# A change to a kernel

A Trainium2 kernel in raw Bass. Each change is traced through the code before it is run; then its result is given, and at the end why.

## The inputs

From the reference program:

~~~python
D_MODEL = 1024
BATCH = 1
SEQ = 2048
DEPTH = 1
DEC_BATCH = 8
DEC_SEQ = 8
PAST_LEN = 2048
PAGE_SIZE = 128
HEAD_DIM = 64
MIX_WIDTH = D_MODEL
A_WIDTH = 3 * MIX_WIDTH // 8
A_HEADS = A_WIDTH // HEAD_DIM
B_WIDTH = 3 * MIX_WIDTH // 8
B_HEADS = B_WIDTH // HEAD_DIM
B_KV_HEADS = B_HEADS // 3
B_KV_WIDTH = B_KV_HEADS * HEAD_DIM
C_WIDTH = MIX_WIDTH - A_WIDTH - B_WIDTH
A_PATTERNS = ((128, 1), (512, 4), (2048, 16))
A_MAX_WINDOW = 2048
B_WINDOW = 128
CONV_WIDTH = 3
FF_DIM = 4 * D_MODEL
NUM_BUCKETS = 32
MAX_DISTANCE = 2048
BLOCK = 128
EPS = 1e-6
SCALE = 1.0 / math.sqrt(HEAD_DIM)
_IN_SIZES = (A_WIDTH, A_WIDTH, A_WIDTH, B_WIDTH, B_KV_WIDTH, B_KV_WIDTH, C_WIDTH, C_WIDTH, C_WIDTH)
IN_WIDTH = sum(_IN_SIZES)
IN_SPLITS = tuple(int(s) for s in np.cumsum(_IN_SIZES)[:-1])
kernel_name = 'hybrid_dilated_swa_conv_decoder_step'
_drawn_inputs = setup_inputs
def setup_inputs(seed: int = 0) -> dict:
    key = jax.random.key(seed)
    ks = jax.random.split(key, 20)
    f32 = jnp.float32
    buf_a = min(A_MAX_WINDOW, PAST_LEN)
    buf_b = min(B_WINDOW, PAST_LEN)
    def nrm(k, shape, s=1.0):
        return s * jax.random.normal(k, shape, f32)
    return {
        'x_prompt': nrm(ks[0], (BATCH, SEQ, D_MODEL)),
        'x_sample': nrm(ks[1], (DEC_BATCH, DEC_SEQ, D_MODEL)),
        'cache_a_k': nrm(ks[2], (DEPTH, DEC_BATCH, buf_a, A_HEADS, HEAD_DIM)),
        'cache_a_v': nrm(ks[3], (DEPTH, DEC_BATCH, buf_a, A_HEADS, HEAD_DIM)),
        'cache_b_k': nrm(ks[4], (DEPTH, DEC_BATCH, buf_b, B_KV_HEADS, HEAD_DIM)),
        'cache_b_v': nrm(ks[5], (DEPTH, DEC_BATCH, buf_b, B_KV_HEADS, HEAD_DIM)),
        'state_conv': nrm(ks[6], (DEPTH, DEC_BATCH, CONV_WIDTH - 1, C_WIDTH)),
        'w_in': nrm(ks[7], (DEPTH, D_MODEL, IN_WIDTH), D_MODEL ** -0.5),
        'w_out': nrm(ks[8], (DEPTH, MIX_WIDTH, D_MODEL), MIX_WIDTH ** -0.5),
        'conv_w': nrm(ks[9], (DEPTH, CONV_WIDTH, C_WIDTH), 0.5),
        'b_sinks': nrm(ks[10], (DEPTH, B_HEADS)),
        'rel_bias': nrm(ks[11], (NUM_BUCKETS, A_HEADS + B_HEADS), 0.5),
        'g_mix_pre': 1.0 + nrm(ks[12], (DEPTH, D_MODEL), 0.1),
        'g_mix_post': 1.0 + nrm(ks[13], (DEPTH, D_MODEL), 0.1),
        'w_up': nrm(ks[14], (DEPTH, D_MODEL, FF_DIM), D_MODEL ** -0.5),
        'w_down': nrm(ks[15], (DEPTH, FF_DIM, D_MODEL), FF_DIM ** -0.5),
        'g_mlp_pre': 1.0 + nrm(ks[16], (DEPTH, D_MODEL), 0.1),
        'g_mlp_post': 1.0 + nrm(ks[17], (DEPTH, D_MODEL), 0.1),
    }
def setup_inputs(seed=0):
    import zlib
    import numpy as np
    out = dict(_drawn_inputs(seed))
    spreads = {}
    factors = {}
    for name, (base, spread) in spreads.items():
        noise = np.random.default_rng([zlib.crc32(name.encode()), seed]).standard_normal(out[name].shape)
        drawn = base * np.exp(spread * noise) if base else spread * noise
        out[name] = __import__('jax').numpy.asarray(drawn.astype(out[name].dtype))
    for name, factor in factors.items():
        out[name] = (out[name] * factor).astype(out[name].dtype)
    return out
~~~

## The kernel

This version passes the check below. Parts that the changes do not touch are left out, as marked.

~~~python
from contextlib import ExitStack
import math
import numpy as np
import concourse.bass as bass
from concourse import mybir
F32 = mybir.dt.float32
F32R = mybir.dt.float32r
ALU = mybir.AluOpType
ACT = mybir.ActivationFunctionType
AX = mybir.AxisListType.X
P = 128
D = 1024
SEQ = 2048
DEC_B, DEC_T = 8, 8
DEC = DEC_B * DEC_T
TOK = SEQ + DEC
TILES = SEQ // P
HD = 64
AH, BH, KVH = 6, 6, 2
AW = AH * HD
BW = BH * HD
KVW = KVH * HD
CW = D - AW - BW
PAST = 2048
BWIN = 128
IN_W = 3 * AW + BW + 2 * KVW + 3 * CW
FBLK = IN_W // P
DBLK = D // P
FF = 4 * D
EPS = 1e-6
SCALE = HD ** -0.5
MASKED = -1e30
BUCKETS = 32
AQ0, AK0, AV0, BQ0, BK0, BV0, CB0, CC0, CX0 = 0, 3, 6, 9, 12, 13, 14, 16, 18
GRP = 352
NGRP = TOK // GRP
assert NGRP * GRP == TOK
def apart(engine):
    engine.nop(nofuse=True)
def f32(ap):
# ... lines 41 to 47 stand in the diff
    def __exit__(self, *exc):
        self.ctx.__exit__(*exc)
        if self.within is None:
            self.nc.clear_and_free_semaphores(self.semaphores)
            self.nc.all_engine_barrier()
    def sb(self, name, shape, dt=F32):
        return self.ctx.enter_context(self.nc.sbuf_tensor(f"{self.name}_{name}", shape, dt))
    def banks(self, name, n):
        return [self.ctx.enter_context(self.nc.psum_tensor(f"{self.name}_{name}{i}", [P, 512], F32)) for i in range(n)]
    def sem(self, name):
        self.semaphores.append(self.nc.alloc_semaphore(f"{self.name}_{name}"))
        return self.semaphores[-1]
# ... lines 60 to 66 stand in the diff
    frm = cache[:, DEC_T * width:].rearrange("b (x n) -> b x n", x=pieces)
    to = out[:, 0:(rows - DEC_T) * width].rearrange("b (x n) -> b x n", x=pieces)
    engine.dma_start(to[b], frm[b]).then_inc(done, 16)
REACH = PAST + 2 * DEC_T
NEAR_COLS = 3 * P
NEAR_FIRST = P - 1
FAR_COLS = 5 * P
FAR_FIRST = P - 1
PART_W = HD + 2
def project(nc, d):
    ORDER = (CC0, CX0, CB0, CC0 + 1, CX0 + 1, CB0 + 1, BK0, BV0, AK0, AK0 + 1, AK0 + 2, AV0, AV0 + 1, AV0 + 2,
             BQ0, BQ0 + 1, BQ0 + 2, AQ0, AQ0 + 1, AQ0 + 2)
    KV_FIRST, KV_BLOCKS = 6, 8
    COLS = ((0, 424), (424, 424), (848, 424), (1272, 424), (1696, 416))
    NG = len(COLS)
    XT = TILES + 1
    X_SLOTS = 8
    SPREAD = 4
    NSPREAD = -(-XT // SPREAD)
    ROWS = 4
    SOURCES = ([("far_exact", c, min(512, REACH - c)) for c in range(0, REACH, 512)] + [("near", 0, NEAR_COLS)] +
               [("far", c, FAR_COLS // 2) for c in (0, FAR_COLS // 2)])
    NCHUNK = len(SOURCES)
    assert sorted(ORDER) == list(range(FBLK)) and COLS[-1][0] + COLS[-1][1] == TOK
    def rows_of(t):
        return DEC if t == TILES else P
    EARLY = 3
    EARLY_TILES = EARLY * SPREAD
    def squared_by_act(t):
        return t % 2 == 0 and t < EARLY_TILES
    def squares_before(t):
        return sum(squared_by_act(y) == squared_by_act(t) for y in range(t))
    ACT_SQUARES = sum(squared_by_act(t) for t in range(XT))
    def spread_chunk(c):
        return (c * SPREAD * P, SPREAD * P) if c < NSPREAD - 1 else (SEQ, DEC)
# ... lines 102 to 124 left out
    with Phase(nc, "pj") as ph:
# ... lines 126 to 208 left out
        block = ph.block()
# ... lines 210 to 236 left out
        @block.sync
# ... lines 238 to 291 left out
        @block.gpsimd
# ... lines 293 to 311 left out
        @block.tensor
# ... lines 313 to 416 left out
        @block.scalar
# ... lines 418 to 513 left out
        @block.vector
        def _(dve):
# ... lines 516 to 530 left out
            def invert(stage, first, last):
                dve.wait_ge(rms_ready, stage + 1)
                nc.vector.reciprocal(rstd[:, first:last], rms[:, first:last]).then_inc(rstd_ready, 1)
                dve.wait_ge(rstd_ready, stage + 1)
                dve.wait_ge(turned_ready, 2 * last)
                for c in range(first // SPREAD, -(-last // SPREAD)):
                    n = spread_chunk(c)[1]
                    m = min(n, P)
                    to = diag[0:m, c * SPREAD * P:c * SPREAD * P + n].rearrange("p (t m) -> p t m", m=m)
                    shape = [m, n // m, m]
                    by = rstd[0:m, c * SPREAD:c * SPREAD + n // m].unsqueeze(2).to_broadcast(shape)
                    nc.vector.tensor_tensor(to, ident[0:m, 0:m].unsqueeze(1).to_broadcast(shape), by, ALU.mult).then_inc(diag_ready, 1)
# ... lines 543 to 567 left out
            def whole(i):
# ... lines 569 to 571 left out
            def convolve(i):
                c = ORDER[i] - CX0
                cc, cx = proj[:, (i - 1) % 2, :], proj[:, i % 2, :]
                whole(i)
# ... lines 576 to 597 left out
            def gate(i):
                c = ORDER[i] - CB0
                whole(i)
                dve.wait_ge(conv_step, 9 * (c + 1))
                nc.vector.tensor_tensor(conv, conv, proj[:, i % 2, :], ALU.mult).then_inc(conv_done, 1)
            for t in range(XT):
# ... lines 604 to 608 left out
                if t == EARLY_TILES:
                    invert(0, 0, EARLY_TILES)
            invert(1, EARLY_TILES, XT)
# ... lines 612 to 638 left out
def attend(nc, d, keep, early):
# ... lines 640 to 651 left out
    JOBS = [(t, "near") if part == 0 else (t, "far") for t in range(len(HEADS))
            for part in range(2 if HEADS[t][0] == "a" else 1)]
    def part_row(j):
        t, what = JOBS[j]
        kind, h = HEADS[t]
        return 2 * AH + h if kind == "b" else (h if what == "near" else AH + h)
    def near_tile(i):
        lo = max(i - 1, 0)
        keys = slice(lo * P, (i + 1) * P)
        return dict(out=i, queries=slice(i * P, (i + 1) * P), keys=keys, n=(i + 1 - lo) * P, values=range(lo, i + 1))
    def far_tile(g, r):
        at = r * GROUPS * P
        return dict(out=4 * g + r, queries=slice(at + g * P, at + (g + 1) * P), keys=slice(at, at + (g + 1) * P), n=(g + 1) * P,
                    values=[4 * b + r for b in range(g + 1)])
    NEAR_UNITS = [[near_tile(2 * i), near_tile(2 * i + 1)] for i in range(TILES // 2)]
    FAR_UNITS = ([[far_tile(0, r) for r in range(4)]] + [[far_tile(1, r), far_tile(1, r + 1)] for r in (0, 2)] +
                 [[far_tile(g, r)] for g in (2, 3) for r in range(4)])
    UNITS = [(j, u) for j in range(len(JOBS)) for u in (NEAR_UNITS if JOBS[j][1] == "near" else FAR_UNITS)]
    NU = len(UNITS)
    assert all(sum(t["n"] for t in u) <= 512 for _, u in UNITS)
    def units_through_job(j):
        return sum(len(NEAR_UNITS if JOBS[x][1] == "near" else FAR_UNITS) for x in range(j + 1))
    def units_through_head(t):
        return units_through_job(max(j for j in range(len(JOBS)) if JOBS[j][0] == t))
    def units_through_set(k):
        return units_through_head(heads_through_set(k) - 1)
    def far_jobs_before(j):
        return sum(JOBS[x][1] == "far" for x in range(j))
    TILES_THROUGH = [sum(len(u) for _, u in UNITS[:n + 1]) for n in range(NU)]
    RAWS = [(what, t) for t in range(len(HEADS)) for what in (("k", "q") if starts_set(t) else ("q",))]
    RAW = 3
    START = 4 * P
    PIECES = [(x, c) for c in (slice(0, START), slice(START, SEQ)) for x in range(2)]
    def splits_through(x):
        return x + 3
# ... lines 687 to 693 stand in the diff
        k_hi = ph.sb("k_hi", [P, 2, SEQ], F32R)
        k_lo = ph.sb("k_lo", [P, 2, SEQ], F32R)
        q2_far = ph.sb("q2_far", [P, SEQ], F32R)
        k_hi_far = ph.sb("k_hi_far", [P, SEQ], F32R)
        k_lo_far = ph.sb("k_lo_far", [P, SEQ], F32R)
        STAGE = STAGES * TILES * (VW + 1)
        stage = early.space("hx", 0, (STAGES, TILES, VW + 1))
        bias_near = early.space("hx", STAGE, (2, 2 * P))
        v_near = [early.space("hx", STAGE + 4 * P, (TILES, VW)), ph.sb("v_near", [P, TILES, VW])]
        v_far = [ph.sb(f"v_far{x}", [P, TILES, VW]) for x in range(2)]
        bias_far = early.space("y", (PROBS + TURNED) * 512, (2, 4 * P))
        first = ph.sb("first", [P, 1 + BH])
        prob = early.space("y", 0, (PROBS, 512))
        p_t = early.space("y", PROBS * 512, (TURNED, 512))
        bias_rows = early.space("part", 0, (PAST + DEC_T,))[0:QH, :]
        score_ps = ph.banks("score", S_BANKS)
        turn_ps = ph.banks("turn", T_BANKS)
        o_ps = ph.banks("o", O_BANKS)
        sink_in = ph.sem("sink_in")
        first_ready = ph.sem("first_ready")
        ones_ready = ph.sem("ones_ready")
        raw_in = ph.sems("raw_in", RAW)
        raw_used = ph.sem("raw_used")
        far_ready = ph.sem("far_ready")
        start_in = ph.sems("start_in", len(PIECES))
        hi_ready = ph.sem("hi_ready")
        near_in = ph.sems("near_in", 2)
        far_in = ph.sems("far_in", 2)
        bias_near_in = ph.sems("bias_near_in", 2)
        bias_far_in = ph.sems("bias_far_in", 2)
        scored = ph.sem("scored")
        biased = ph.sem("biased")
        exped = ph.sem("exped")
        turned = ph.sem("turned")
        t_copied = ph.sem("t_copied")
        weighed = ph.sem("weighed")
        o_copied = ph.sem("o_copied")
        stored = early.stored
        cache_out = ph.sem("cache_out")
        pt_rows = d["pt"].rearrange("f p t -> (f p) t")
        PW = 3 * AH * (VW + 1)
        block = ph.block()
        @block.sync
        def _(sp):
# ... lines 738 to 753 left out
            def load_values(k):
                kind, h = SETS[k]
                if k >= 2:
                    sp.wait_ge(weighed, units_through_set(k - 2))
# ... lines 758 to 776 left out
            def store(j):
                t, what = JOBS[j]
                sp.wait_ge(o_copied, units_through_job(j))
# ... lines 780 to 789 left out
                    load_raw(RAWS.index((what, t)))
            def load_rest(t):
                load_bias(t)
                if starts_set(t):
                    load_values(set_of(t))
            load_raws(0)
            load_bias(0)
            sp.dma_start(ident[:], d["c_ident"]).then_inc(early.ident_in, 16)
            for x in range(2):
                load_raw(x, 1)
            load_values(0)
            load_raws(1)
            load_rest(1)
            load_raws(2)
            for j in range(len(JOBS)):
                t = JOBS[j][0]
                if j and JOBS[j - 1][0] != t:
                    if t + 1 < len(HEADS):
                        load_rest(t + 1)
                    if t + 2 < len(HEADS):
                        load_raws(t + 2)
                if j:
                    store(j - 1)
                    if j == 1:
                        load_decode_masks(sp, d, keep)
                    if 2 <= j < 2 + DEC_T:
                        load_decode_bias(sp, d, keep, bias_rows, j - 2)
                    if j == 2 + DEC_T:
                        load_decode_keys(sp, d, keep, 0)
                    if j == 4 + DEC_T:
                        load_decode_keys(sp, d, keep, 1)
                    if j == len(JOBS) - 2:
                        sp.wait_ge(raw_used, splits_through(len(RAWS) - 1))
                        load_decode_values(sp, d, early.first_values(), 0, keep.v_first_in)
                    if j <= DEC_B:
# ... lines 825 to 831 stand in the diff
        def _(pool):
            for x in range(2):
                nc.gpsimd.memset(v_near[x][:, :, HD:VW], 1.0).then_inc(ones_ready, 1)
                nc.gpsimd.memset(v_far[x][:, :, HD:VW], 1.0).then_inc(ones_ready, 1)
            nc.gpsimd.memset(keep.own[:], 0.0).then_inc(keep.masks_zeroed, 1)
            nc.gpsimd.memset(keep.pick[:], 0.0).then_inc(keep.masks_zeroed, 1)
            def split(x):
                what, t = RAWS[x]
                pool.wait_ge(raw_in[x % RAW], 32 * ((x + 1) // RAW if x % RAW < 2 else x // RAW + 1))
                from_raw = raw[:, x % RAW, :]
                if what == "q":
                    if t >= 2:
                        pool.wait_ge(scored, units_through_head(t - 2))
                    nc.gpsimd.tensor_copy(q2[:, t % 2, :], from_raw).then_inc(hi_ready, 1)
                    pool.wait_ge(hi_ready, splits_through(x))
                    nc.gpsimd.tensor_tensor(q2[HD:P, t % 2, :], raw[HD:P, x % RAW, :], f32(q2[HD:P, t % 2, :]),
                                            ALU.subtract).then_inc(raw_used, 1)
                    pool.wait_ge(raw_used, splits_through(x))
                else:
                    k = set_of(t)
                    if k >= 2:
                        pool.wait_ge(scored, units_through_set(k - 2))
                    nc.gpsimd.tensor_copy(k_hi[:, k % 2, :], from_raw).then_inc(hi_ready, 1)
                    pool.wait_ge(hi_ready, splits_through(x))
                    nc.gpsimd.tensor_tensor(k_lo[:, k % 2, :], from_raw, f32(k_hi[:, k % 2, :]),
                                            ALU.subtract).then_inc(raw_used, 1)
            def regroup(t):
                k = set_of(t)
                j = JOBS.index((t, "far"))
                if t > BH:
                    pool.wait_ge(scored, units_through_job(j - 2))
                for x, (to, frm) in enumerate(((q2_far, q2[:, t % 2, :]), (k_hi_far, k_hi[:, k % 2, :]), (k_lo_far, k_lo[:, k % 2, :]))):
                    if x == 0:
                        pool.wait_ge(raw_used, splits_through(RAWS.index(("q", t))))
                    nc.gpsimd.tensor_copy(to[:, :].rearrange("p (r n) -> p r n", r=RES),
# ... lines 867 to 874 left out
        @block.tensor
        def _(pe):
# ... lines 877 to 893 left out
                for tile in tiles:
                    out = score_ps[n % S_BANKS][:, at:at + tile["n"]]
                    q, hi, lo = ((q2[:, t % 2, :], k_hi[:, k % 2, :], k_lo[:, k % 2, :]) if what == "near" else
                                 (q2_far, k_hi_far, k_lo_far))
                    pe.matmul(out, q[:, tile["queries"]], hi[:, tile["keys"]], start=True, stop=False)
                    last = pe.matmul(out, q[:, tile["queries"]], lo[:, tile["keys"]], start=False, stop=True)
                    at += tile["n"]
                last.then_inc(scored, 1)
            def turn(n):
                tiles = UNITS[n][1]
                if n == 0:
                    pe.wait_ge(early.ident_in, 16)
                pe.wait_ge(exped, n + 1)
                if n >= T_BANKS:
                    pe.wait_ge(t_copied, n - T_BANKS + 1)
                for c in range(0, sum(tile["n"] for tile in tiles), P):
                    last = pe.transpose(turn_ps[n % T_BANKS][:, c:c + P], prob[:, n % PROBS, c:c + P], ident[:])
                last.then_inc(turned, 1)
            def weigh(n):
                j, tiles = UNITS[n]
                t, what = JOBS[j]
                k = set_of(t)
                v = v_near if what == "near" else v_far
                if n == 0 or UNITS[n - 1][0] != j:
                    if what == "near":
                        pe.wait_ge(near_in[k % 2], 16 * (k // 2 + 1))
                    else:
                        pe.wait_ge(far_in[k % 2], 16 * GROUPS * (k // 2 + 1 - KVH // 2))
                pe.wait_ge(t_copied, n + 1)
                if n >= O_BANKS:
                    pe.wait_ge(o_copied, n - O_BANKS + 1)
                c = 0
                for i, tile in enumerate(tiles):
                    for b in tile["values"]:
                        last = pe.matmul(o_ps[n % O_BANKS][:, i * VW:(i + 1) * VW], p_t[:, n % TURNED, c:c + P], v[k % 2][:, b, :],
                                         start=(b == tile["values"][0]), stop=(b == tile["values"][-1]))
                        c += P
                last.then_inc(weighed, 1)
            pe.wait_ge(ones_ready, 4)
            for n in range(NU + 3):
                if n < NU:
                    score(n)
                if 0 <= n - 2 < NU:
                    turn(n - 2)
                if 0 <= n - 3 < NU:
                    weigh(n - 3)
        @block.scalar
        def _(act):
            act.dma_start(first[:, 1:], d["b_sinks"].partition_broadcast(P)).then_inc(sink_in, 16)
            for i, (x, c) in enumerate(PIECES):
                act.wait_ge(start_in[i], 32)
                nc.scalar.copy((k_hi, q2)[x][:, 0, c], raw[:, x, c]).then_inc(hi_ready, 1)
            def exp(n):
                j, tiles = UNITS[n]
                act.wait_ge(biased, TILES_THROUGH[n])
                at = 0
                for tile in tiles:
                    row = prob[:, n % PROBS, at:at + tile["n"]]
                    last = nc.scalar.activation(row, row, ACT.Exp, bias=stage[:, j % STAGES, tile["out"], VW:VW + 1], scale=-1.0)
                    at += tile["n"]
                last.then_inc(exped, 1)
            def copy_turned(n):
                c = sum(tile["n"] for tile in UNITS[n][1])
                act.wait_ge(turned, n + 1)
                if n >= TURNED:
                    act.wait_ge(weighed, n - TURNED + 1)
                nc.scalar.copy(p_t[:, n % TURNED, 0:c], turn_ps[n % T_BANKS][:, 0:c]).then_inc(t_copied, 1)
            for n in range(NU + 2):
                if 0 <= n - 1 < NU:
                    exp(n - 1)
                if 0 <= n - 2 < NU:
                    copy_turned(n - 2)
        @block.vector
        def _(dve):
            nc.vector.memset(first[:, 0:1], -MASKED).then_inc(first_ready, 1)
            dve.wait_ge(sink_in, 16)
# ... lines 970 to 1004 left out
            def copy_out(n):
                j, tiles = UNITS[n]
                o = tiles[0]["out"]
                dve.wait_ge(weighed, n + 1)
                m = len(tiles)
                nc.vector.tensor_copy(stage[:, j % STAGES, o:o + m, 0:VW],
                                      o_ps[n % O_BANKS][:, 0:m * VW].rearrange("p (m e) -> p m e", e=VW)).then_inc(o_copied, 1)
            for n in range(NU + 4):
                if 0 <= n - 4 < NU:
                    copy_out(n - 4)
                if n < NU:
# ... lines 1016 to 1024 left out
class MergeInputs:
    def __init__(self, ph):
        self.phase = ph
# ... lines 1028 to 1133 left out
def out_and_mlp(nc, d, early):
# ... lines 1135 to 1197 left out
    UNITS = [step for step in STEPS if step[0] in ("op", "up", "down")]
    NU = len(UNITS)
# ... lines 1200 to 1225 left out
    def merge_at(step, phase):
# ... lines 1227 to 1229 left out
        for half in range(2):
            if i == 3 * half + phase:
# ... lines 1232 to 1251 left out
    with Phase(nc, "ml", early.phase) as ph:
# ... lines 1253 to 1300 left out
        cache_out = ph.sem("cache_out")
# ... lines 1302 to 1308 left out
        block = ph.block()
# ... lines 1310 to 1349 left out
                frm = d["x1"][row:row + m, :]
            engine.dma_start(res[0:m, u % 2, :], frm).then_inc(res_in[u % 2], 16)
        def store_y(engine, g, j):
            t0, m = tiles(g)[j]
            row = SPANS[g][0] + t0
            engine.wait_ge(res_used, RES.index(("x1", g, j)) + 1)
            engine.dma_start(y_s if row == SEQ else y_p[row:row + m, :], y[0:m, j, :]).then_inc(y_out, 16)
        @block.sync
        def _(sp):
            def load_raw(n):
                kind, g, part, i = UNITS[n]
                if n // 2 >= RAW:
                    sp.wait_ge(w_lo_ready, n + 2 - 2 * RAW)
                at, landed = raw[:, n // 2 % RAW, :], raw_in[n // 2 % RAW]
                if kind == "up":
                    sp.dma_start(at.rearrange("p (k m) -> p k m", m=2 * P), up_v[(part * PF + i) // 2]).then_inc(landed, 16)
                    return
                half, k = divmod(i, PD)
                cols = slice(half * HALF, (half + 1) * HALF)
                frm = out_v[k // 2] if kind == "op" else down_v[(part * PD + k) // 2]
                sp.dma_start(at.rearrange("p (k c) -> p k c", c=HALF), frm[:, :, cols]).then_inc(landed, 16)
            load_part(sp, d, early, MERGED_EARLY)
            load_part(sp, d, early, MERGED_EARLY + 1)
            load_convs(sp, 1)
            for n in range(2 * RAW, NU, 2):
                load_raw(n)
                if n == 8:
                    sp.dma_start(gain_post[:], d["g_mix_post"].partition_broadcast(P)).then_inc(gain_in, 16)
                    sp.dma_start(gain_pre[:], d["g_mlp_pre"].partition_broadcast(P)).then_inc(gain_in, 16)
                if n == 16:
                    sp.dma_start(gain[:], d["g_mlp_post"].partition_broadcast(P)).then_inc(const_in, 16)
            for j in CLOSING_ORDER[0:2]:
                load_res(sp, "x1", NG - 1, j)
            for place, j in enumerate(CLOSING_ORDER):
                store_y(sp, NG - 1, j)
                if place + 2 < MT:
                    load_res(sp, "x1", NG - 1, CLOSING_ORDER[place + 2])
            sp.wait_ge(y_out, 16 * tile_of(NG, 0))
        @block.gpsimd
        def _(pool):
            def combine(t):
                if t >= 2 * PROMPT_TILES:
                    pool.wait_ge(filled, turns_through(("h", t // PROMPT_TILES - 1, 0, t % PROMPT_TILES)))
                merge_combine(pool, nc, early, t)
            def add_residual(what, g, j):
                u, m = RES.index((what, g, j)), tiles(g)[j][1]
                at = (mixed(g) if what == "x" else y)[0:m, j, :]
                pool.wait_ge(scaled, u + 1)
                pool.wait_ge(res_in[u % 2], 16 * (u // 2 + 1))
                nc.gpsimd.tensor_tensor(at, at, res[0:m, u % 2, :], ALU.add).then_inc(res_used, 1)
            def split_lo(n):
                pool.wait_ge(w_hi_ready, n + 1)
                nc.gpsimd.tensor_tensor(split_of(w_lo, n), raw_of(n), f32(split_of(w_hi, n)),
                                        ALU.subtract).then_inc(w_lo_ready, 1)
            def low(step):
                kind, g, part, i = step
                for c, (c0, m) in enumerate(chunks(g)):
                    z = FIRST_Z[step] + c
                    pool.wait_ge(a_hi_done, z + 1)
                    prompt = min(m, GT - DEC - c0)
                    last = nc.gpsimd.tensor_tensor(a_lo[:, i, c0:c0 + prompt], a[:, z % 2, 0:prompt],
                                                   f32(a_hi[:, i, c0:c0 + prompt]), ALU.subtract)
                    if prompt < m:
                        last = nc.gpsimd.tensor_tensor(a_hi[:, i, GT:], a[:, z % 2, prompt:m],
                                                       f32(a_hi[:, i, c0 + prompt:c0 + m]), ALU.subtract)
                    last.then_inc(a_lo_done, 1)
            for n in range(AHEAD):
                split_lo(n)
            for n in range(NU):
                step = UNITS[n]
                if n + AHEAD < NU:
                    split_lo(n + AHEAD)
                if step[0] == "up":
                    low(step)
                if step in CHAIN and CHAIN[step][1] < len(tiles(CHAIN[step][0])):
                    add_residual("x", *CHAIN[step])
# ... lines 1426 to 1433 left out
                if merge_at(step, 4) is not None:
                    combine(merge_at(step, 4))
                if merge_at(step, 0) is not None:
                    merge_difference(pool, nc, early, merge_at(step, 0))
                if merge_at(step, 2) is not None:
                    merge_denominators(pool, nc, early, merge_at(step, 2))
        @block.tensor
        def _(pe):
# ... lines 1442 to 1499 left out
            def down_tile(n, j):
# ... lines 1501 to 1509 left out
                for b in range(DF):
# ... lines 1511 to 1519 left out
                    for p, w in ((act_hi, hi), (act_hi, lo), (act_lo, hi)):
                        last = pe.matmul(out, p[:, f, t0:t0 + m], w[:, b, :], start=(f == 0 and p is act_hi and w is hi),
                                         stop=(f == PF - 1 and p is act_lo))
                if k0 == PD - 1:
                    last.then_inc(y_done, 1)
                elif n < NU - CLOSING and j == len(tiles(g)) - 1:
                    last.then_inc(down_used, 1)
            def products_by_tile():
                first, second, third = range(NU - CLOSING, NU)
# ... lines 1529 to 1542 left out
            for step in STEPS:
# ... lines 1544 to 1550 left out
                elif step[0] in ("op", "down"):
                    if n < NU - CLOSING:
# ... lines 1553 to 1555 left out
        @block.scalar
        def _(act):
# ... lines 1558 to 1643 left out
            for step in STEPS:
# ... lines 1645 to 1651 left out
                else:
                    if n + AHEAD < NU:
# ... lines 1654 to 1666 left out
                    if merge_at(step, 1) is not None:
# ... lines 1668 to 1680 left out
                    if kind == "up" and i == 3:
                        b = g * PARTS + part
                        cache, out = ((d["cache_a_k"], d["o_a_k_s"]), (d["cache_a_v"], d["o_a_v_s"]))[b // DEC_B]
                        copy_cache(act, cache, out, b % DEC_B, 160, cache_out)
# ... lines 1685 to 1688 left out
            act.wait_ge(cache_out, 16 * DEC_B * 2)
        @block.vector
        def _(dve):
# ... lines 1692 to 1805 left out
            for step in STEPS:
# ... lines 1807 to 1813 left out
                else:
# ... lines 1815 to 1825 left out
                    if merge_at(step, 0) is not None:
# ... lines 1827 to 1831 left out
                    if merge_at(step, 3) is not None:
# ... lines 1833 to 1884 left out
def load_decode_bias(sp, d, keep, bias_rows, q):
    rows = slice(q * AH, (q + 1) * AH)
    near = AH * NEAR_COLS + 2 * P - 1 - BWIN - q
    sp.dma_start(bias_rows[rows, :], bass.AP(d["source"].tensor, DEC_T - 1 - q, [[REACH, AH], [1, PAST + DEC_T]])).then_inc(keep.const_in, 16)
    sp.dma_start(keep.bias[rows, A_KEYS:A_KEYS + DEC_T],
                 bass.AP(d["source_near"].tensor, near + BWIN, [[NEAR_COLS, BH], [1, DEC_T]])).then_inc(keep.const_in, 16)
    sp.dma_start(keep.bias[rows, A_KEYS + DEC_T:],
                 bass.AP(d["source_near"].tensor, near, [[NEAR_COLS, BH], [1, BWIN]])).then_inc(keep.const_in, 16)
    sp.dma_start(keep.sink[rows, :], d["b_sinks"].rearrange("l h -> h l")).then_inc(keep.const_in, 16)
def place_decode_bias(dve, nc, keep, bias_rows):
    dve.wait_ge(keep.const_in, 16 * CONST_LOADS)
    far = bias_rows[:, 0:PAST - NEAR].rearrange("p (g r) -> p g r", r=16)[:, :, 0:DEC_T]
    nc.vector.tensor_scalar(keep.minus_sink[:], keep.sink[:], -1.0, None, ALU.mult).then_inc(keep.bias_ready, 1)
    nc.vector.tensor_copy(keep.bias[LEFT, 0:FAR_T * P].rearrange("p (g r) -> p g r", r=DEC_T), far).then_inc(keep.bias_ready, 1)
    nc.vector.tensor_copy(keep.bias[LEFT, FAR_T * P:A_KEYS], bias_rows[:, PAST - NEAR:]).then_inc(keep.bias_ready, 1)
    dve.wait_ge(keep.bias_ready, 3)
    nc.vector.tensor_copy(keep.bias[RIGHT, 512:A_KEYS], keep.bias[LEFT, 512:A_KEYS]).then_inc(keep.bias_ready, 1)
def load_decode_keys(sp, d, keep, b):
    s = b % 2
    flat = d["cache_a_k"].rearrange("l b t h e -> (l b) t (h e)")[b]
    new = d["kv"][SEQ:, :].rearrange("(b t) c -> b t c", t=DEC_T)[b]
    for t in range(FAR_T):
        far = flat[t * 2 * P:(t + 1) * 2 * P, :].rearrange("(g r) c -> g r c", r=16)[:, 0:DEC_T, :]
        sp.dma_start(keep.k[:, s, t, :], far).then_inc(keep.k_in[s], 16)
    sp.dma_start(keep.k[:, s, FAR_T:, :], flat[PAST - NEAR:, :].rearrange("(t p) c -> p t c", p=P)).then_inc(keep.k_in[s], 16)
    sp.dma_start(keep.kb[:, s, :], d["cache_b_k"].rearrange("l b t h e -> (l b) t (h e)")[b]).then_inc(keep.k_in[s], 16)
    sp.dma_start(keep.k_new[:, s, 0:AW], new[:, 0:AW]).then_inc(keep.k_in[s], 16)
    sp.dma_start(keep.k_new[:, s, AW:], new[:, 2 * AW:2 * AW + KVW]).then_inc(keep.k_in[s], 16)
def decode(nc, d, keep, early):
    QUADS = [range(0, 4), range(4, 8), range(8, KT)]
    TURNS = [(0, 0), (1, 0), (0, 1), (1, 1), (0, 2), (1, 2), (3, 0), (2, 0), (2, 1), (2, 2)]
    NX = len(TURNS)
    CHUNKS = 4
    CHUNK_COLS = ((0, 512), (512, 512), (1024, A_KEYS - 1024), (A_KEYS, B_KEYS))
    CHUNK_SIDE = (LEFT, RIGHT, RIGHT, LEFT)
    CHUNK_BANK = (0, 0, 1, 1)
# ... lines 1921 to 1927 stand in the diff
        v_new = ph.sb("v_new", [P, 2, AW + KVW])
        k_t = ph.sb("k_t", [P, KEYS, 512])
        prob = ph.sb("prob", [QH, 2, A_KEYS + B_KEYS + 1])
        low = ph.sb("low", [QH, 2, CHUNKS])
        least = ph.sb("least", [QH, 2])
        total = ph.sb("total", [P, 2, 2])
        inverse = ph.sb("inverse", [P, 2])
        picked_by = ph.sb("picked_by", [P, 2, DEC_T])
        p_t = ph.sb("p_t", [P, KT + 2, SIDE])
        o = ph.sb("o", [P, 2, AH * HD])
        rows = [ph.sb("rows", [DEC_T, AW + BW]), early.hx[0:DEC_T, PROMPT_TILES, 0:AW + BW]]
        kt_ps = ph.banks("kt", TURNED)
        s_ps = ph.banks("s", 2)
        pt_ps = ph.banks("pt", 1)[0]
        o_ps = ph.banks("o", 1)[0]
        misc_ps = ph.banks("misc", 1)[0]
        zeroed = ph.sem("zeroed")
        q_zeroed = ph.sem("q_zeroed")
        q_placed = ph.sem("q_placed")
        v_in = ph.sems("v_in", 2)
        v_new_in = ph.sems("v_new_in", 2)
        kt_ready = ph.sem("kt_ready")
        kt_copied = ph.sem("kt_copied")
        scored = ph.sem("scored")
        biased = ph.sem("biased")
        least_ready = ph.sem("least_ready")
        sink_placed = ph.sem("sink_placed")
        exped = ph.sem("exped")
        pt_ready = ph.sem("pt_ready")
        pt_copied = ph.sem("pt_copied")
        weighed = ph.sem("weighed")
        norm_step = ph.sem("norm_step")
        o_masked = ph.sem("o_masked")
        picked = ph.sem("picked")
        rows_copied = ph.sem("rows_copied")
        rows_out = [ph.sem("rows_out"), early.rows_out]
        ZEROED = 4
        NORM = 4
        block = ph.block()
        def turn_cols(x):
            return CHUNK_COLS[TURNS[x][0]][1]
        def merged_at(x):
            return {0: (0, 1), 1: (2,), 2: (3,), 3: (4,), 4: (5,)}.get(x, ())
        @block.sync
        def _(sp):
            def load_keys(b):
                if b >= 2:
                    sp.wait_ge(kt_ready, NX * (b - 1))
                load_decode_keys(sp, d, keep, b)
            for b in range(2, DEC_B):
                load_keys(b)
                if b == 2:
                    for done, stores in zip(early.stored, early.stores):
                        sp.wait_ge(done, 16 * stores)
                for t in merged_at(b - 2):
                    load_part(sp, d, early, t)
            sp.wait_ge(weighed, 2)
            for n in range(0, 2 * RAW_SLOTS, 2):
                load_out_weights(sp, d, early, n)
            for j in range(PROMPT_TILES):
                load_conv(sp, d, early, 0, j, j * P, P)
        @block.gpsimd
        def _(pool):
            nc.gpsimd.memset(v_new[:], 0.0).then_inc(zeroed, 1)
            nc.gpsimd.memset(p_t[:], 0.0).then_inc(zeroed, 1)
            nc.gpsimd.memset(o[:], 0.0).then_inc(zeroed, 1)
            nc.gpsimd.memset(total[:], 1.0).then_inc(zeroed, 1)
            def load_values(b):
                s = b % 2
                new = d["kv"][SEQ:, :].rearrange("(b t) c -> b t c", t=DEC_T)[b]
                if b >= 3:
                    pool.wait_ge(weighed, 2 * (b - 1))
                if b:
                    load_decode_values(pool, d, v[:, s, :], b, v_in[s])
                if b == 2:
                    pool.wait_ge(weighed, 2)
                pool.dma_start(v_new[0:DEC_T, s, 0:AW], new[:, AW:2 * AW]).then_inc(v_new_in[s], 16)
                pool.dma_start(v_new[DEC_T:2 * DEC_T, s, AW:], new[:, 2 * AW + KVW:]).then_inc(v_new_in[s], 16)
            pool.wait_ge(zeroed, ZEROED)
            for b in range(DEC_B + 2):
                if b < DEC_B:
                    load_values(b)
                for t in merged_at(b - 5):
                    merge_combine(pool, nc, early, t)
                for t in merged_at(b - 4):
                    merge_denominators(pool, nc, early, t)
                for t in merged_at(b - 3):
                    merge_difference(pool, nc, early, t)
        @block.tensor
        def _(pe):
            def turn_keys(b, x):
                s, n = b % 2, NX * b + x
                if x == 0:
                    pe.wait_ge(keep.k_in[s], 16 * KEY_LOADS * (b // 2 + 1))
                if n >= TURNED:
                    pe.wait_ge(kt_copied, n - TURNED + 1)
                out = kt_ps[n % TURNED]
                chunk, pair = TURNS[x]
                if chunk == 3:
                    pe.transpose(out[:, 0:DEC_T], keep.k_new[:, s, AW:], ident[0:DEC_T, 0:DEC_T])
                    last = pe.transpose(out[:, DEC_T:B_KEYS], keep.kb[:, s, :], ident[:])
# ... lines 2029 to 2061 left out
            def weigh(b):
# ... lines 2063 to 2079 left out
                pe.matmul(o_ps[left, a], p_t[:, TILE_NEW, :], v_new[:, s, a], start=False, stop=True).then_inc(weighed, 1)
                pe.matmul(o_ps[right, kv], p_t[:, TILE_NEW, :], v_new[:, s, kv], start=True, stop=False)
                pe.matmul(o_ps[right, kv], p_t[:, TILE_B, :], values[:, KT * AW:], start=False, stop=True).then_inc(weighed, 1)
# ... lines 2083 to 2106 left out
        @block.scalar
        def _(act):
# ... lines 2109 to 2128 left out
            def copy_probs(b):
                act.wait_ge(pt_ready, 2 * b + 1)
                if b:
                    act.wait_ge(weighed, 2 * b)
# ... lines 2133 to 2159 left out
        @block.vector
        def _(dve):
# ... lines 2162 to 2180 left out
                start = keep.minus_sink[:, 0:1] if i == 3 else -MASKED
                nc.vector.tensor_tensor_reduce(prob[:, s, c0:c0 + m], s_ps[CHUNK_BANK[i]][side, 0:m], keep.bias[side, c0:c0 + m], -1.0,
                                               start, ALU.add, ALU.min, low[:, s, i:i + 1]).then_inc(biased, 1)
            def lowest(b):
                dve.wait_ge(biased, CHUNKS * b + 4)
                nc.vector.tensor_reduce(least[:, b % 2:b % 2 + 1], low[:, b % 2, 0:3], AX, ALU.min).then_inc(least_ready, 1)
            def invert(b):
                s, at = b % 2, NORM * b
                dve.wait_ge(exped, 2 * (b + 1))
                nc.vector.tensor_copy(total[RIGHT, s, :], total[LEFT, s, :]).then_inc(norm_step, 1)
                dve.wait_ge(norm_step, at + 1)
                nc.vector.reciprocal(inverse[BOTH, :], total[BOTH, s, :]).then_inc(norm_step, 1)
                dve.wait_ge(norm_step, at + 2)
                if b:
                    dve.wait_ge(picked, 2 * b)
                for i in range(2):
                    nc.vector.tensor_scalar(picked_by[BOTH, i, :], keep.pick[BOTH, :], inverse[BOTH, i:i + 1], None, ALU.mult).then_inc(norm_step, 1)
            def mask(b):
                if b:
                    dve.wait_ge(picked, 2 * b)
                dve.wait_ge(weighed, 2 * (b + 1))
                nc.vector.tensor_tensor(o[BOTH, 0, :], o_ps[BOTH, 0:AW], keep.own[BOTH, :, :].rearrange("p h e -> p (h e)"), ALU.mult).then_inc(o_masked, 1)
                heads = o[RIGHT, 1, :].rearrange("p (h e) -> p h e", h=BH)
                for kv in range(KVH):
                    src = o_ps[RIGHT, AW + kv * HD:AW + (kv + 1) * HD].unsqueeze(1).to_broadcast([QH, 3, HD])
                    nc.vector.tensor_tensor(heads[:, 3 * kv:3 * kv + 3, :], src, keep.own[RIGHT, 3 * kv:3 * kv + 3, :], ALU.mult).then_inc(o_masked, 1)
            place_queries()
            for c in range(DEC_B + 1):
                if c >= 2:
                    mask(c - 2)
                    invert(c - 2)
                if c < DEC_B:
                    for i in (0, 1, 3, 2):
                        add_bias(c, i)
                    lowest(c)
                for t in merged_at(c - 4):
# ... lines 2217 to 2224 stand in the diff
    own[scores, scores % AH] = 1.0
    pick = np.zeros((DEC_T * AH, DEC_T), np.float32)
    pick[scores, scores // AH] = 1.0
    scale = np.ones((P, FBLK), np.float32)
    scale[:, AQ0:AK0] = scale[:, BQ0:BK0] = SCALE
    return {"c_ident": np.eye(P, dtype=np.float32), "c_scale": scale, "c_own": own, "c_pick": pick,
            "c_bucket_a": bucket_rows(PAST + DEC_T - 1 - np.arange(REACH), a_counts),
            "c_bucket_near": bucket_rows(2 * P - 1 - np.arange(NEAR_COLS), b_counts),
            "c_bucket_far": bucket_rows(4 * (4 * P - 1 - np.arange(FAR_COLS)), far_counts)}
SCRATCH = {
    "pt": (FBLK, P, TOK),
    "kv": (TOK, D),
    "oct": (2, P, TOK),
    "source": (AH, REACH),
    "source_near": (AH + BH, NEAR_COLS),
    "source_far": (AH, FAR_COLS),
    "spread_near": (AH + BH, P, NEAR_COLS),
    "spread_far": (AH, P, FAR_COLS),
    "part": (SEQ, 2 * AH + BH, PART_W),
    "mix": (DEC, AW + BW),
    "x1": (TOK, D),
}
def build(nc, tensors):
    scratch = {name: nc.dram_tensor(f"scratch_{name}", shape, F32).ap() for name, shape in SCRATCH.items()}
    d = {**tensors, **scratch}
    project(nc, d)
    em = Phase(nc, "em")
    with em:
        early = MergeInputs(em)
        with Phase(nc, "dk", em) as ph:
            keep = DecodeInputs(ph)
            attend(nc, d, keep, early)
            decode(nc, d, keep, early)
        out_and_mlp(nc, d, early)
_INS = ["x_prompt", "x_sample", "cache_a_k", "cache_a_v", "cache_b_k", "cache_b_v", "state_conv", "w_in", "w_out",
# ... lines 2260 to 2280 left out
~~~

## The check

Each version is built for the chip and then run in the instruction-level simulator with its race detector on. The run must end, and the outputs must be finite and agree with the reference within bounds. A version can fail by a data race, a semaphore race, a deadlock, NaN or inf, wrong values, a read of memory that it has not written, or a refusal by the build. The simulator fills memory that was never written with NaN and refuses most reads of bytes that still belong to an earlier tile.

## Change 1, to the kernel above

~~~diff
--- before.py
+++ after.py
@@ -41,7 +41,7 @@
     return ap.bitcast(F32)
 class Phase:
     def __init__(self, nc, name, within=None):
-        self.nc, self.name, self.ctx, self.within = nc, name, ExitStack(), within
+        self.nc, self.name, self.ctx, self.within, self.whole = nc, name, ExitStack(), within, None
         self.semaphores = within.semaphores if within else []
     def __enter__(self):
         return self
@@ -60,7 +60,11 @@
     def sems(self, name, n):
         return [self.sem(f"{name}{i}") for i in range(n)]
     def block(self):
-        return self.ctx.enter_context(self.nc.Block())
+        if self.within is not None:
+            return self.within.block()
+        if self.whole is None:
+            self.whole = self.ctx.enter_context(self.nc.Block())
+        return self.whole
 def copy_cache(engine, cache, out, b, pieces, done):
     rows, width = cache.shape[2], cache.shape[3] * cache.shape[4]
     cache, out = (a.rearrange("l b t h e -> (l b) (t h e)") for a in (cache, out))
@@ -687,7 +691,7 @@
     S_BANKS, T_BANKS, O_BANKS = 3, 3, 2
     PROBS, TURNED = 4, 3
     STAGES = 3
-    with Phase(nc, "at") as ph:
+    with Phase(nc, "at", early.phase) as ph:
         ident = early.ident
         raw = early.raw
         q2 = ph.sb("q2", [P, 2, SEQ], F32R)
@@ -825,7 +829,6 @@
                         copy_cache(sp, d["cache_b_k"], d["o_b_k_s"], j - 1, 16, cache_out)
                         copy_cache(sp, d["cache_b_v"], d["o_b_v_s"], j - 1, 16, cache_out)
             store(len(JOBS) - 1)
-            sp.wait_ge(cache_out, 16 * DEC_B * 2)
             for s in range(STAGES):
                 early.stores[s] = sum(1 if JOBS[j][1] == "near" else GROUPS for j in range(s, len(JOBS), STAGES))
         @block.gpsimd
@@ -1921,7 +1924,7 @@
     SCORED_AT = (5, 6, 10, 7)
     KEYS, TURNED = 6, 3
     TILE_B, TILE_NEW = KT, KT + 1
-    with Phase(nc, "de") as ph:
+    with Phase(nc, "de", early.phase) as ph:
         ident = early.ident
         q_all = ph.sb("q_all", [P, DEC_B, 4, DEC_T, AH])
         v = ph.sb("v", [P, 2, V_COLS])
@@ -2217,8 +2220,8 @@
                     merge_invert(dve, nc, early, t)
                 for t in merged_at(c - 2):
                     merge_lowest(dve, nc, early, t)
+            invert(DEC_B - 1)
             mask(DEC_B - 1)
-            invert(DEC_B - 1)
 def constants():
     scores = np.arange(DEC_T * AH)
     own = np.zeros((DEC_T * AH, AH, HD), np.float32)
~~~

### Trace

1. The hunks in order.
   - `Phase.__init__`: adds the field `whole`.
   - `Phase.block`: a phase with `within` asks its parent, so one `nc.Block()` is entered on the outermost phase's stack.
   - attend: `Phase(nc, "at", early.phase)`; sync loses `sp.wait_ge(cache_out, 16 * DEC_B * 2)`.
   - decode: `Phase(nc, "de", early.phase)`.
   - decode's vector tail: `invert(DEC_B - 1)` now comes before `mask(DEC_B - 1)`.

2. What the new block covers. `MergeInputs(em)` sets `self.phase = ph`, so `early.phase` is `em`, whose `within` is None. "at", "de" and "ml" all reach `em.block()`: the first call, in attend, enters the Block, and the next two return `self.whole`. It is exited only when `em` exits. "pj" has no parent and keeps its own block, its exit, and `all_engine_barrier()`. `em` is entered before attend, so the stack is open. The recursion is sound.

3. What goes away with the old form. Before, "at" and "de" had `within` None, so `__exit__` left the block, freed the tensors, ran `clear_and_free_semaphores`, then `all_engine_barrier()`. Now `if self.within is None` is false for both. Only `self.ctx.__exit__` runs, and it gives back the SBUF and PSUM tensors while emitting no wait. Each engine's decode stream therefore follows its own attend stream directly, and does the same again into "ml". Do the first instructions of decode carry waits that replace the barrier?

4. The pool stream in decode begins:
   `nc.gpsimd.memset(v_new[:], 0.0).then_inc(zeroed, 1)`
   `nc.gpsimd.memset(p_t[:], 0.0).then_inc(zeroed, 1)`
   `nc.gpsimd.memset(o[:], 0.0).then_inc(zeroed, 1)`
   `nc.gpsimd.memset(total[:], 1.0).then_inc(zeroed, 1)`
   No wait stands before the first of them. The only wait near, `pool.wait_ge(zeroed, ZEROED)`, comes after and counts pool's own writes. The Trainium skill's architecture overview states that engines run their own instruction streams and meet only through semaphores.

5. Which bytes are these? Both phases allocate on top of the same live tensors (`early` and `keep`). In attend, offsets from that base are q2 0 to 16384 (2*2048*4), k_hi to 32768, k_lo to 49152, q2_far to 57344, k_hi_far to 65536, and k_lo_far to 73728.
   In decode, q_all is 8*4*8*6*4 = 6144 bytes. For v, `values[:, KT * AW:]` holds the B values. TURNS and QUADS with `range(8, KT)`, plus CHUNK_COLS, fit KT = 10 and A_KEYS = 1288, so V_COLS is 3840 + 128 = 3968 and v is 31744 bytes, ending at 37888. v_new is 2*512*4 = 4096 bytes: 37888 to 41984. That lies in k_lo, across slot 0 (32768 to 40960) and slot 1 (40960 on).
   k_t is 12288, to 54272. prob is 2*(1288+136+1)*4 = 11400, to 65672. low, least, total, inverse and picked_by add 32+8+16+8+64, to 65800. So p_t starts near 65.8 KB, inside k_lo_far. Small alignment padding does not move these out. KT is inferred, yet the far end of attend's tensors (k_lo_far, then v_near and v_far) covers a wide span, so a modest error still lands on live attend bytes.

6. Who still reads them when pool arrives? The last head t = 11 is an "a" head: `if t > BH` in regroup places the a heads after the b heads. Its jobs are near, then far. PE near scoring reads `k_lo[:, k % 2, :]`; far scoring reads `k_lo_far` in `pe.matmul(out, q[:, tile["queries"]], lo[:, tile["keys"]], start=False, stop=True)`. Pool's last attend work is `regroup(11)`, which writes `k_lo_far`. Its printed wait is `pool.wait_ge(scored, units_through_job(j - 2))`: with j the last job, that is the far job of head 10, not job j-1 (near of head 11) and not job j.
   The far scoring of job j cannot be covered by a wait ahead of regroup, because PE needs regroup's result first. FAR_UNITS has 1 + 2 + 8 = 11 units, so 11 units of PE reads of k_lo_far follow that copy. Pool reaches `memset(p_t)` after a short memset of v_new. Lines 867 to 874 close the pool stream unseen; nothing printed orders these reads.

7. Could another semaphore order it indirectly? `scored` comes from PE, and pool does not wait on its last value in any printed line. `ones_ready` and `hi_ready` point from pool or ACT outward. Pool's next cross-engine wait in decode is `pool.wait_ge(weighed, 2)` at b == 2, after all the memsets, and that `weighed` is de's own semaphore. The write-after-read pair p_t memset against PE's k_lo_far read therefore remains open, and `memset(v_new)` against PE's near reads of k_lo is a second open pair.

8. PSUM under the same merge. Attend holds 3+3+2 banks; decode holds kt 3, s 2, pt, o, misc. PE's `turn_keys` writes banks 0 to 2, formerly score_ps. PE's last attend unit waits `t_copied` NU, which follows exped and biased for every unit, so DVE is finished with the score banks. ACT's turned reads are finished too. For bank 6, DVE's copy_out precedes DVE's own bias work, on which decode's weighing depends. No first fault arises from PSUM.

9. The removed `cache_out` wait. Those copies go from input caches to outputs and touch no reused SBUF. They need only finish before `em` ends. With one common clear at `em`'s exit, no printed wait on attend's `cache_out` itself stands before the clear, so this is a possible semaphore complaint, but at the far end of the run.

10. The swapped tail. invert(7) waits exped 16, norm_step 29 and 30, and picked 14; picked 14 comes from b = 6, whose mask(6) and invert(6) ran at c = 8. mask(7) waits picked 14 and weighed 16. Neither needs the other's output, so no cycle forms. In the loop mask precedes invert, and the two write different tensors (o; picked_by). This closes.

11. The decode to "ml" seam has no barrier either: sync starts with `load_part` and `load_convs`, and pool with `split_lo`, whose `pool.wait_ge(w_hi_ready, n + 1)` comes before its write; what else joins them with decode's readers is left to unseen lines. This is secondary.

12. Names stay distinct by the prefixes `at_`, `de_` and `ml_`. Whether the builder accepts an engine's body twice in one Block is not shown, so it gives no finding.

13. Weighing: the reuse of attend's SBUF by decode's unguarded pool memsets, while PE still scores the last far job, is met first and does not depend on values. The late clear of `cache_out` comes afterward. The forecast is a data race, with a smaller chance that a builder rule on repeated bodies stops it earlier.

Verdict before the run: it fails with a data race (chance of passing: 6 in 100).

### Result

The version failed with a data race.

~~~text
RaceCondition: Single-core race (core 0)
WRITE(de_v_new) without proper synchronization with prior op READ(at_k_lo) which is PE instruction #4251, but this WRITE is only synchronized with PE instructions through #4241.
Prior Instruction I-6766 :  PE Matmult out=[dt.float32@at_score2_set:[[512, 128], [1, 128]]] in=[dt.float32r@at_k_lo_set+2048:[[4096, 128], [1, 128]], dt.float32r@at_q2_set+2048:[[4096, 128], [1, 128]]] start_tensor_calc=False stop_tensor_calc=True tile_size=(128, 128) tile_position=(0, 0) 
Current Instruction I-9115 :  PL Memset out=[dt.float32@de_v_new_set:[[1024, 128], [1, 1024]]] mode=Const constant=0  update:S[de_zeroed]++1
~~~

## Why change 1 failed

Another version passed the same check. Against the failing version:

~~~diff
--- before.py
+++ after.py
@@ -829,6 +829,7 @@
                         copy_cache(sp, d["cache_b_k"], d["o_b_k_s"], j - 1, 16, cache_out)
                         copy_cache(sp, d["cache_b_v"], d["o_b_v_s"], j - 1, 16, cache_out)
             store(len(JOBS) - 1)
+            early.caches_out = cache_out
             for s in range(STAGES):
                 early.stores[s] = sum(1 if JOBS[j][1] == "near" else GROUPS for j in range(s, len(JOBS), STAGES))
         @block.gpsimd
@@ -932,6 +933,7 @@
                                          start=(b == tile["values"][0]), stop=(b == tile["values"][-1]))
                         c += P
                 last.then_inc(weighed, 1)
+            early.weighed, early.o_copied, early.units = weighed, o_copied, NU
             pe.wait_ge(ones_ready, 4)
             for n in range(NU + 3):
                 if n < NU:
@@ -1388,6 +1390,7 @@
                 if place + 2 < MT:
                     load_res(sp, "x1", NG - 1, CLOSING_ORDER[place + 2])
             sp.wait_ge(y_out, 16 * tile_of(NG, 0))
+            sp.wait_ge(early.caches_out, 16 * DEC_B * 2)
         @block.gpsimd
         def _(pool):
             def combine(t):
@@ -1991,6 +1994,7 @@
                 load_conv(sp, d, early, 0, j, j * P, P)
         @block.gpsimd
         def _(pool):
+            pool.wait_ge(early.weighed, early.units)
             nc.gpsimd.memset(v_new[:], 0.0).then_inc(zeroed, 1)
             nc.gpsimd.memset(p_t[:], 0.0).then_inc(zeroed, 1)
             nc.gpsimd.memset(o[:], 0.0).then_inc(zeroed, 1)
~~~

Attend and decode now share one block, and `if self.within is None` skips `clear_and_free_semaphores` and `all_engine_barrier()` between them. Pool goes straight from its attend work to `nc.gpsimd.memset(v_new[:], 0.0)`.

By recount, with KT = 10 inferred and no padding, v_new is bytes 37888 to 41984. Slot 1 of k_lo starts at 40960, so its first 256 key columns are hit. The message reads k_lo at element 2048, which is that slot.

Pool's last printed wait on `scored` is `pool.wait_ge(scored, units_through_job(j - 2))`, the end of head 10's far job. The ids fit: after #4241 come 4 transposes, 4 weighing matmuls and the hi matmul, so #4251 is the first lo matmul of head 11's near job. That unit is n = 143, and 143 % 3 = 2 gives score2.

The rule comes from the architecture skill page: engines meet only through semaphores. `pool.wait_ge(early.weighed, early.units)`, fed by the line that stores `weighed` and `NU`, orders the memsets after PE's last attend matmul. That is a cure.

A chip would be exposed too. The page calls unsynchronised access a real hazard, and zeros from p_t can land in k_lo_far before PE scores it. Not run.

The trace in hindsight. Steps 3 to 7 decided it: no barrier at the seam, unguarded Pool memsets, overlap with k_lo and k_lo_far. Step 7 names the very pair in the message.

Step 13 is false in its ranking: "while PE still scores the last far job, is met first". The message names `memset(v_new)` against #4251, a k_lo read in head 11's near job.

Steps 5 and 6 lean on an inferred KT and on left-out ends of Pool's stream; the message supports both.

Step 9's doubt stays a possibility only: the passing version adds `sp.wait_ge(early.caches_out, 16 * DEC_B * 2)`, the full 256, so it does not test it.

The pass settles step 12, since the builder accepts repeated bodies, and reports no race at step 11's seam in the simulator only.

To carry over. When phases that reuse SBUF are merged into one block and lose the barrier between them, check that each engine's writes in the later phase are ordered after the last reads and writes of those bytes in the earlier phase, by whichever engine.
